# A change to a kernel

A Trainium2 kernel in Tile. Each change is traced through the code before it is run; then its result is given, and at the end why.

## The inputs

From the reference program:

~~~python
D_MODEL = 1024
BATCH = 1
SEQ = 1024
DEPTH = 1
DEC_BATCH = 8
DEC_SEQ = 1
PAST_LEN = 4096
PAGE_SIZE = 128
EXPAND = 2
D_MIX = EXPAND * D_MODEL
C_A = 3 * D_MIX // 8
HD_A = 64
H_A = C_A // HD_A
PATTERNS = ((128, 1), (512, 4), (2048, 16))
MAX_WINDOW = 2048
DIL_BLOCK = 128
C_B = D_MIX // 4
G_B = 8
SGU_CHUNK = 128
C_C = D_MIX - C_A - C_B
K_C = 128
H_C = C_C // K_C
V_C = C_C // H_C
HG_CHUNK = 16
SPLITS = (C_A,) * 4 + (C_B,) * 3 + (C_C,) * 4
N_IN = sum(SPLITS)
EPS = 1e-6
F32 = jnp.float32
kernel_name = 'hybrid_dilated_sgu_hgrn2_step'
_first_inputs = setup_inputs
_narrow_inputs = setup_inputs
_drawn_inputs = setup_inputs
def setup_inputs(seed: int = 0) -> dict:
    key = jax.random.key(seed)
    ks = jax.random.split(key, 18)
    nrm = jax.random.normal
    wbuf = min(MAX_WINDOW, PAST_LEN)
    return {
        'x_prompt': nrm(ks[0], (BATCH, SEQ, D_MODEL), F32),
        'x_sample': nrm(ks[1], (DEC_BATCH, DEC_SEQ, D_MODEL), F32),
        'cache_k': nrm(ks[2], (DEPTH, DEC_BATCH, wbuf, H_A, HD_A), F32),
        'cache_v': nrm(ks[3], (DEPTH, DEC_BATCH, wbuf, H_A, HD_A), F32),
        'state_hgrn': 0.5 * nrm(ks[4], (DEPTH, DEC_BATCH, H_C, K_C, V_C), F32),
        'norm_g': 1.0 + 0.02 * nrm(ks[5], (DEPTH, D_MODEL), F32),
        'w_in': nrm(ks[6], (DEPTH, D_MODEL, N_IN), F32) * D_MODEL ** -0.5,
        'q_norm_g': 1.0 + 0.02 * nrm(ks[7], (DEPTH, C_A), F32),
        'k_norm_g': 1.0 + 0.02 * nrm(ks[8], (DEPTH, C_A), F32),
        'sgu_ln_g': 1.0 + 0.02 * nrm(ks[9], (DEPTH, C_B), F32),
        'sgu_ln_b': 0.02 * nrm(ks[10], (DEPTH, C_B), F32),
        'sgu_w': nrm(ks[11], (DEPTH, G_B, SGU_CHUNK, SGU_CHUNK), F32) * SGU_CHUNK ** -0.5,
        'sgu_b': 0.02 * nrm(ks[12], (DEPTH, G_B, SGU_CHUNK), F32),
        'hgrn_lb_logits': 0.5 * nrm(ks[13], (DEPTH, C_C), F32),
        'hgrn_norm_g': 1.0 + 0.02 * nrm(ks[14], (DEPTH, C_C), F32),
        'w_out': nrm(ks[15], (DEPTH, D_MIX, D_MODEL), F32) * D_MIX ** -0.5,
    }
def setup_inputs(seed=0):
    import zlib
    import numpy as np
    out = dict(_first_inputs(seed))
    spreads = {}
    factors = {}
    for name, (base, spread) in spreads.items():
        noise = np.random.default_rng([zlib.crc32(name.encode()), seed]).standard_normal(out[name].shape)
        drawn = base * np.exp(spread * noise) if base else spread * noise
        out[name] = jnp.asarray(drawn.astype(out[name].dtype))
    for name, factor in factors.items():
        out[name] = (out[name] * factor).astype(out[name].dtype)
    return out
def setup_inputs(seed=0):
    out = dict(_narrow_inputs(seed))
    wider = {'q_norm_g': 12.0,
     'k_norm_g': 3.28,
     'sgu_ln_g': 3.24,
     'sgu_ln_b': 3.06,
     'sgu_b': 11.83,
     'hgrn_norm_g': 8.73}
    for name, times in wider.items():
        mean = out[name].mean()
        out[name] = (mean + times * (out[name] - mean)).astype(out[name].dtype)
    return out
def setup_inputs(seed=0):
    import zlib
    import numpy as np
    out = dict(_drawn_inputs(seed))
    spreads = {}
    factors = {'q_norm_g': 5.29}
    for name, (base, spread) in spreads.items():
        noise = np.random.default_rng([zlib.crc32(name.encode()), seed]).standard_normal(out[name].shape)
        drawn = base * np.exp(spread * noise) if base else spread * noise
        out[name] = jnp.asarray(drawn.astype(out[name].dtype))
    for name, factor in factors.items():
        out[name] = (out[name] * factor).astype(out[name].dtype)
    return out
~~~

## The kernel

This version passes the check below. Parts that the changes do not touch are left out, as marked.

~~~python
from contextlib import ExitStack
import numpy as np
import concourse.bass as bass
import concourse.tile as tile
from concourse import mybir
F32 = mybir.dt.float32
F32R = mybir.dt.float32r
BF16 = mybir.dt.bfloat16
U8 = mybir.dt.uint8
AF = mybir.ActivationFunctionType
ALU = mybir.AluOpType
AX = mybir.AxisListType
PSUM = bass.MemoryType.PSUM
DRAM = bass.MemoryType.DRAM
P = 128
D = 1024
KD = D // P
S = 1024
NT = S // P
NS = 8
L = S + NS
TC = L // 3
NW = 256
HA = 12
E = 64
CB = 512
HC = 6
EPS = 1e-6
WB = 2048
OFF_Q, OFF_K, OFF_V, OFF_AZ = 0, 768, 1536, 2304
OFF_BU, OFF_BV, OFF_BZ = 3072, 3584, 4096
OFF_CQ, OFF_CF, OFF_CI, OFF_CZ = 4608, 5376, 6144, 6912
LEVELS = (32, 8, 2)
RUNS = ((0, 1, 3), (3, 3, 1), (4, 2, 2))
NEG = -3.0e38
BIG = 3.0e38
LIM = 43.0
N_BIG, N_S2, N_S2B, N_PQ, N_W, N_WL, N_GT, N_RAW, N_E = 16, 6, 2, 5, 4, 4, 2, 6, 3
def _count(d):
    d = np.asarray(d)
    c = ((d >= 0) & (d <= 128)).astype(np.float32)
    c += ((d >= 0) & (d <= 512) & (d % 4 == 0))
    c += ((d >= 0) & (d <= 2048) & (d % 16 == 0))
    return c.astype(np.float32)
def shape_constants():
    i = np.arange(P)
    o = np.arange(NT)
    c = {}
    c["ident"] = np.eye(P, dtype=np.float32)
    tok = 4 * (i % 32) + i // 32
    cm = np.zeros((P, NT, P), np.float32)
# ... lines 52 to 59 left out
    for li, w in enumerate(LEVELS[1:]):
        for blk, (k, q) in enumerate(((0, 1), (1, 2), (2, 3), (1, 3), (0, 2), (0, 3))):
            t = (4 * w * np.arange(8 // w)[:, None] + q * w + np.arange(w)[None, :]).reshape(-1)
            o = 96 + 96 * li + 16 * blk
            lm[:, o:o + 16] = np.tile((i[:, None] % 32 // (4 * w) == t // (4 * w)) & (i[:, None] // w % 4 == k), 2)
# ... lines 65 to 75 left out
def hybrid_step(tc, ins, outs, parts=("A", "D", "B", "C", "O"), dbg=None):
# ... lines 77 to 81 left out
    def mm(out, lhsT, rhs, start, stop):
        nc.tensor.matmul(out, lhsT=lhsT, rhs=rhs, start=start, stop=stop)
    with tc.tile_pool(name="const", bufs=1) as cp, tc.tile_pool(name="sb", bufs=1) as sb, \
            tc.tile_pool(name="ps", bufs=1, space=PSUM) as pm:
        def wk(nm, shape=(P, L), dt=F32):
            return sb.tile(list(shape), dt, tag="big", name=nm, bufs=N_BIG)
        def inp(nm, shape=(P, L), dt=F32):
            return sb.tile(list(shape), dt, tag="big", name=nm, bufs=N_BIG)
        def s2(nm, dt=F32, shape=(P, 512)):
            return sb.tile(list(shape), dt, tag="s2", name=nm, bufs=N_S2)
        def ee(nm, shape=(P, 512), dt=F32):
            return sb.tile(list(shape), dt, tag="e", name=nm, bufs=N_E)
        def s2b(nm, dt=F32, shape=(P, 512)):
            return sb.tile(list(shape), dt, tag="s2b", name=nm, bufs=N_S2B)
        def pq(nm, shape=(P, 512), dt=F32):
            return sb.tile(list(shape), dt, tag="pq", name=nm, bufs=N_PQ)
        def small(nm, n, p=P, dt=F32, bufs=2, tag=None):
            return sb.tile([p, n], dt, tag=tag or f"sm{n}", name=nm, bufs=bufs)
        def psum(tag, nm, bufs, n=512):
            return pm.tile([P, n], F32, tag=tag, name=nm, bufs=bufs)
        def p_proj(nm):
            return psum("proj", nm, 2)
        def p_tr(nm):
            return psum("tr", nm, 1)
        def p_st(nm):
            return psum("st", nm, 4)
        def p_pv(nm):
            return psum("pv", nm, 1)
        def p_dk(nm):
            return psum("tr", nm, 1)
        def p_big(nm):
            return psum("st", nm, 4)
        tc.keep_in_program_order(nc.scalar.preload_act_table_set("natural_log_exp_and_others"))
        def gate(dst, ps, nm):
            t = small(nm, TC, tag="gt", bufs=N_GT)
            nc.vector.tensor_scalar(dst, ps, -LIM, None, ALU.max)
            nc.scalar.activation(t, dst, AF.Exp, scale=-1.0)
            nc.scalar.activation(t, t, AF.Ln, bias=1.0)
            nc.scalar.activation(t, t, AF.Exp, scale=-1.0)
            nc.vector.tensor_tensor(dst, dst, t, ALU.mult)
        def rstd(out, ss, scale, tmp, t2):
            nc.vector.tensor_scalar(tmp, ss, scale, EPS, ALU.mult, ALU.add)
            nc.scalar.activation(out, tmp, AF.Ln)
            nc.scalar.activation(out, out, AF.Exp, scale=-0.5)
            nc.vector.tensor_tensor(t2, out, out, ALU.mult)
            nc.vector.scalar_tensor_tensor(tmp, tmp, -0.5, t2, ALU.mult, ALU.mult)
            nc.vector.scalar_tensor_tensor(out, tmp, 1.5, out, ALU.add, ALU.mult)
        ident = cp.tile([P, P], F32, name="ident")
        nc.scalar.dma_start(ident, ins["ident"])
        ones = cp.tile([P, P], F32, name="ones")
        nc.gpsimd.memset(ones, 1.0)
        eps = cp.tile([P, 1], F32, name="eps")
        nc.vector.memset(eps, EPS)
        tiny = cp.tile([P, 1], F32, name="tiny")
        nc.vector.memset(tiny, 1.0e-37)
        ysT = cp.tile([P, 2 * KD, NS], F32, name="ysT")
# ... lines 138 to 140 left out
        def load_w(cols, nm):
            blk = []
            for i in range(KD // 2):
                hi = sb.tile([P, 2, NW], F32R, tag="whi", name=f"wh_{nm}_{i}", bufs=N_W)
                lo = sb.tile([P, 2, NW], F32R, tag="wlo", name=f"wl_{nm}_{i}", bufs=N_WL)
                raw = sb.tile([P, 2, NW], F32, tag="raw", name=f"wr_{nm}_{i}", bufs=N_RAW)
# ... lines 147 to 154 left out
        hs = cp.tile([P, KD, NS], F32, name="hs")
        h_t = [[sb.tile([P, 4, L], F32R, tag="h", name=f"h{w}{j}", bufs=4) for j in range(2)] for w in range(2)]
        def h_sl(w, k, sl):
            return h_t[w][k // 4][:, k % 4, sl]
# ... lines 159 to 191 left out
        def wsl(blk, k, a, b):
            hi, lo, _ = blk[k // 2]
            return hi[:, k % 2, a:b], lo[:, k % 2, a:b]
        def proj_nat(blk, t, out):
            for k in range(KD):
                whi, wlo = wsl(blk, k, 0, NW)
                sl = slice(t * P, (t + 1) * P)
                mm(out, h_sl(0, k, sl), whi, k == 0, False)
                mm(out, h_sl(0, k, sl), wlo, False, False)
                mm(out, h_sl(1, k, sl), whi, False, k == KD - 1)
        def rows8(ps, K, i0=0, n=None):
            n = n or len(K)
            for i, (rows, w) in enumerate(K, i0):
                g = 32 * (i % 4)
                mm(ps[g:g + NS, :NW], rows, w, i < 4, i >= n - 4)
        def add_groups(dst, ps):
            nc.scalar.copy(dst, ps[32:32 + NS, :NW])
            for g in (64, 96, 0):
                nc.vector.tensor_tensor(dst, ps[g:g + NS, :NW], dst, ALU.add)
        def proj_nat_s(blk, nm):
            ps = p_proj(f"pss_{nm}")
            rows8(ps, [(hs[:, k, :], blk[k // 2][2][:, k % 2, :]) for k in range(KD)])
            dst = small(f"sd_{nm}", NW, NS, tag="sdst")
            add_groups(dst, ps)
            return dst
        def proj_T(blk, a, c, out):
            for k in range(KD):
                whi, wlo = wsl(blk, k, a, a + P)
                sl = slice(c * TC, (c + 1) * TC)
                mm(out, whi, h_sl(0, k, sl), k == 0, False)
                mm(out, whi, h_sl(1, k, sl), False, False)
                mm(out, wlo, h_sl(0, k, sl), False, k == KD - 1)
        new_k, new_v = (outs[n][0, 0].rearrange("s h e -> s (h e)") for n in ("o_kp", "o_vp"))
        masks = sb.tile([P, 2, NT, P], BF16, tag="mask", name="masks", bufs=1)
# ... lines 226 to 229 left out
        qkg = cp.tile([P, 2, 6], F32, name="qkg")
# ... lines 231 to 272 left out
        def s_out(n):
            return outs[n][0, :, 0].rearrange("b h e -> b (h e)")
        VW = 2 * (E + 1)
        def v_proj(sp):
            blk = load_w([(OFF_V + sp * NW, NW)], f"v{sp}")
            st = proj_nat_s(blk, f"v{sp}")
            V = []
# ... lines 280 to 306 left out
        def v_far(p):
            vr = pq(f"vf{p}", (P, 4, P))
            nc.sync.dma_start(vr, v_d[:, p * P:(p + 1) * P].rearrange("(k r) c -> k r c", r=4))
            fh = ee(f"fh{p}", (P, 4, VW), F32R)
            fl = (pq if p % 2 else ee)(f"fl{p}", (P, 4, P), F32R)
            nc.gpsimd.memset(fh.rearrange("p t (h e) -> p t h e", h=2)[:, :, :, E].bitcast(F32), 1.0)
            hi = fh.rearrange("p a (h e) -> p a h e", h=2)[:, :, :, 0:E]
            src = vr.rearrange("p a (h e) -> p a h e", h=2)
            nc.scalar.copy(hi, src)
            nc.gpsimd.tensor_tensor(fl.rearrange("p a (h e) -> p a h e", h=2), src, hi.bitcast(F32), ALU.subtract)
            return fh, fl
        def az_proj(sp):
            blk = load_w([(OFF_AZ + sp * NW, NW)], f"az{sp}")
            Z = [inp(f"az{sp}_{j}") for j in range(2)]
            for j in range(2):
                for c in range(3):
                    ps = p_proj(f"paz{sp}_{j}_{c}")
                    proj_T(blk, j * P, c, ps[:, :TC])
                    gate(Z[j][:, c * TC:(c + 1) * TC], ps[:, :TC], f"azt{sp}_{j}_{c}")
                nc.scalar.copy(ysT[:, 2 * sp + j, :], Z[j][:, S:L])
            return Z
        def qk_layout(p, nats):
            T = {(n, h): wk(f"{n}{p}_{h}", (P if n in ("KK", "QQ") else E + 1, S), F32R)
# ... lines 330 to 356 left out
        GROUPS = ([[(0, 0, 4)], [(3, 3, 1), (1, 1, 3)], [(2, 2, 2)]],
                  [[(4, 4, 4)], None, [(7, 7, 1), (5, 5, 3)], [(6, 6, 2), (3, 4, 1)]])
        def attn_head(p, h, tiles, V, F, z):
# ... lines 360 to 362 left out
            for qc in range(2):
                M = small(f"M{p}_{h}_{qc}", 12, tag="M")
# ... lines 365 to 376 left out
                M = M[:, 8:12] if qc else M[:, 0:8:2]
# ... lines 378 to 382 left out
            for qc in range(2):
# ... lines 384 to 386 left out
                for gi, parts in enumerate(groups):
# ... lines 388 to 390 left out
                    if parts is None:
# ... lines 392 to 395 left out
                        o = 512
                    else:
                        for kb, q0, nb in parts:
                            qs = slice(q0 * P, (q0 + nb) * P)
                            c0 = (q0 - 4 * qc) * P
                            prods.append((slice(o, o + nb * P), slice(kb * P, (kb + 1) * P), [QQ[:, qs], Q1[:, qs]],
                                          vh[:, kb], vl[:, kb], lambda m, c0=c0, n=nb * P: pv[0:m, c0:c0 + n]))
                            o += nb * P
                    for cols, ks, (qa, qb), _, _, _ in prods:
                        mm(st[:, cols], KK[:, ks], qa, True, False)
                        mm(st[:, cols], K1[:, ks], qb, False, True)
                    plo = s2(f"pl{nm}", F32R)
                    nc.scalar.activation(st[:, :o], st[:, :o], AF.Exp)
                    if parts is None:
                        s3 = st.rearrange("p (r j) -> p r j", r=4)
                        nc.vector.scalar_tensor_tensor(s3, s3, BIG, cmask[:, None, 5 * P:6 * P].to_broadcast([P, 4, P]),
                                                       ALU.min, ALU.mult)
                    elif parts[-1][0] == 3:
                        for c, m in ((0, P), (2 * P, 2 * P)):
                            n = 2 * P - c // 2
                            nc.vector.scalar_tensor_tensor(st[:, c:c + n], st[:, c:c + n], BIG, cmask[:, m:m + n],
                                                           ALU.min, ALU.mult)
                    else:
                        m0 = P if len(parts) == 1 else 0
                        nc.vector.scalar_tensor_tensor(st[:, :o], st[:, :o], BIG, cmask[:, m0:m0 + o], ALU.min, ALU.mult)
                    phi = s2(f"ph{nm}", F32R)
                    nc.scalar.copy(phi[:, :o], st[:, :o])
                    nc.vector.tensor_tensor(plo[:, :o], st[:, :o], phi[:, :o].bitcast(F32), ALU.subtract)
                    for i, (cols, _, _, v, l, out) in enumerate(prods):
                        v1 = v[:, h * (E + 1):(h + 1) * (E + 1)]
                        mm(out(E + 1), v1, phi[:, cols], gi == 0 and i == 0, False)
                        mm(out(E), l[:, h * E:(h + 1) * E], phi[:, cols], False, False)
                        mm(out(E + 1), v1, plo[:, cols], False, gi == len(groups) - 1 and i == len(prods) - 1)
                r = slice(h * E, (h + 1) * E)
                cs = slice(qc * 512, qc * 512 + 512)
                nc.scalar.copy(den[qc][E + 32 * h:E + 32 * h + 1, :], pv[E:E + 1, :])
                zv = z[r, cs].rearrange("p (b i r) -> p b r i", b=4, r=4)
                nc.vector.tensor_tensor(zv, zv, pv4[0:E], ALU.mult)
        def attn_core(p, nats, V, z, tiles=None):
            tiles = tiles or qk_layout(p, nats)
            F = v_far(p)
            for h in range(2):
                attn_head(p, h, tiles[h], V, F, z)
            return p, z
        def normalise(p, z):
            for qc in range(2):
                cs = slice(qc * 512, qc * 512 + 512)
                pb = p_big(f"pb{p}_{qc}")
                mm(pb, sel, den[qc], True, True)
                nc.scalar.activation(pb, pb, AF.Ln)
                nc.scalar.activation(pb, pb, AF.Exp, scale=-1.0)
                zv = z[:, cs].rearrange("p (b i r) -> p b r i", b=4, r=4)
                nc.vector.tensor_tensor(zv, zv, pb.rearrange("p (b r i) -> p b r i", b=4, r=4), ALU.mult)
            nc.sync.dma_start(y_d[p * P:(p + 1) * P, :], z[:, :S])
# ... lines 450 to 454 left out
        def attention():
            done = None
            for sp in range(3):
# ... lines 458 to 461 left out
                V = v_proj(sp)
                Z = az_proj(sp)
# ... lines 464 to 469 left out
        osT = cp.tile([P, HC, NS], F32, name="osT")
        zsT = cp.tile([P, HC, NS], F32, name="zsT")
        gn = cp.tile([P, HC], F32, name="gn")
        tc.keep_in_program_order(nc.scalar.dma_start(gn, ins["hgrn_norm_g"][0].rearrange("(h v) -> v h", v=P)))
        lb = cp.tile([P, HC], F32, name="lb")
        lb1 = cp.tile([P, HC], F32, name="lb1")
# ... lines 476 to 485 left out
        def c_proj_qf(h):
            blk = load_w([(OFF_CQ + h * P, P), (OFF_CF + h * P, P)], f"cqf{h}")
            f, q, kk = inp(f"f{h}"), inp(f"q{h}"), inp(f"k{h}")
            for j, dst in ((1, kk), (0, q)):
                for c in range(3):
                    ps = p_proj(f"pc{h}_{j}_{c}")
                    proj_T(blk, j * P, c, ps[:, :TC])
                    cs = slice(c * TC, (c + 1) * TC)
                    if j == 0:
                        gate(q[:, cs], ps[:, :TC], f"qt{h}_{c}")
                    else:
                        nc.scalar.activation(kk[:, cs], ps[:, :TC], AF.Exp, scale=-1.0)
                if j == 1:
                    nc.vector.tensor_scalar(kk, kk, 2.0 ** 62, None, ALU.min)
                    nc.scalar.activation(f, kk, AF.Ln, bias=1.0)
                    nc.scalar.activation(f, f, AF.Exp, scale=-1.0)
                    for c in range(3):
                        cs = slice(c * TC, (c + 1) * TC)
                        t = small(f"ft{h}_{c}", TC, tag="gt", bufs=N_GT)
                        nc.vector.scalar_tensor_tensor(t, kk[:, cs], 1.0, f[:, cs], ALU.add, ALU.mult)
                        nc.vector.scalar_tensor_tensor(f[:, cs], t, 2.0, f[:, cs], ALU.subtract, ALU.mult)
            nc.vector.scalar_tensor_tensor(kk, kk, lb1[:, h:h + 1], f, ALU.mult, ALU.mult)
            nc.scalar.activation(f, f, AF.Identity, scale=lb1[:, h:h + 1], bias=lb[:, h:h + 1])
            qw = small(f"qs{h}", 5 * NS, tag="qs", bufs=2)
            nc.gpsimd.memset(qw[:, 3 * NS:], 0.0)
            qs = qw[:, 0:3 * NS].rearrange("p (a b) -> p a b", a=3)
            for i, x in enumerate((q, f, kk)):
                nc.scalar.copy(qs[:, i, :], x[:, S:L])
            return q, f, kk, qw
        def c_proj_i(hp):
            blk = load_w([(OFF_CI + hp * NW, NW)], f"ci{hp}")
            st = proj_nat_s(blk, f"ci{hp}")
            nc.sync.dma_start(qkv_d[3, :, hp * NW:(hp + 1) * NW], st)
            V = [inp(f"V{hp}_{j}", (P, NT, P)) for j in range(2)]
            for g in range(4):
                ps = p_proj(f"pi{hp}_{g}").rearrange("p (a b) -> p a b", a=2)
                for j in range(2):
                    proj_nat(blk, 2 * g + j, ps[:, j, :])
                for j in range(2):
                    nc.scalar.copy(V[j][:, 2 * g:2 * g + 2, :], ps[:, :, j * P:(j + 1) * P])
            return V
        def c_proj_z(hp):
            blk = load_w([(OFF_CZ + hp * NW, NW)], f"cz{hp}")
            Z = [inp(f"cz{hp}_{j}") for j in range(2)]
            for j in range(2):
                for c in range(3):
                    ps = p_proj(f"pcz{hp}_{j}_{c}")
                    proj_T(blk, j * P, c, ps[:, :TC])
                    gate(Z[j][:, c * TC:(c + 1) * TC], ps[:, :TC], f"czt{hp}_{j}_{c}")
            for j in range(2):
                nc.scalar.copy(zsT[:, 2 * hp + j, :], Z[j][:, S:L])
            return Z
        def levels(nm, b, q, f, G, H):
            T = []
            for li, w in enumerate(LEVELS):
                n = 64 // w
                t = s2(f"T{nm}_{li}", shape=(P, 640))
                K = t[:, 0:256]
                Q = t[:, 256:640].rearrange("p (b n w) -> p b n w", b=6, w=w)
                g3, h3 = (x[:, b].rearrange("p (n w) -> p n w", w=w) for x in (G, H))
                g4, q4 = (x[:, b].rearrange("p (n j w) -> p j n w", j=4, w=w) for x in (G, q))
                nc.vector.tensor_tensor(K.rearrange("p (n w) -> p n w", w=w), g3[:, :, w - 1:w].to_broadcast([P, 4 * n, w]),
                                        h3, ALU.subtract)
                nc.vector.tensor_tensor(Q[:, 0:3], g4[:, 1:4], g4[:, 0:3, :, w - 1:w].to_broadcast([P, 3, n, w]), ALU.subtract)
                nc.scalar.activation(t[:, 0:448], t[:, 0:448], AF.Exp)
                dec = small(f"dec{nm}_{li}", 2 * n, tag="dec").rearrange("p (j n) -> p j n", j=2)
                nc.scalar.copy(dec, Q[:, 0:2, :, w - 1])
                nc.vector.tensor_tensor(Q[:, 0:3], Q[:, 0:3], q4[:, 1:4], ALU.mult)
                nc.vector.tensor_tensor(Q[:, 3], Q[:, 2], dec[:, 1, :, None].to_broadcast([P, n, w]), ALU.mult)
                nc.vector.tensor_tensor(Q[:, 4:6], Q[:, 1:4:2], dec[:, 0:1, :, None].to_broadcast([P, 2, n, w]), ALU.mult)
                T.append((K.rearrange("p (c s) -> p c s", c=2), t[:, 256:640].rearrange("p (b c s) -> p c b s", b=6, c=2)))
            last = ee(f"T{nm}_q", (P, 8, 48))
            nc.scalar.copy(last[:, :, 0:32], q[:, b].rearrange("p (g s) -> p g s", s=32))
            nc.vector.tensor_tensor(last[:, :, 32:], *(x[:, b].rearrange("p (g n t) -> p g n t", g=8, t=2)[:, :, :, 1]
                                                       for x in (f, q)), ALU.mult)
            return T, last
        def c_head(h, q, f, kk, qw, V, z, At, lmask, dmask):
            G, eG, H = (wk(f"{n}{h}") for n in ("G", "eG", "H"))
            nc.scalar.activation(H[:, :S], kk[:, :S], AF.Ln, bias=tiny)
            nc.vector.tensor_scalar(G[:, :S], f[:, :S], 2.0 ** -63, None, ALU.max)
            nc.scalar.activation(G[:, :S], G[:, :S], AF.Ln)
            for c in range(NT):
                cs = slice(c * P, (c + 1) * P)
                nc.vector.tensor_tensor_scan(G[:, cs], ones, G[:, cs], 0.0, ALU.mult, ALU.add)
                if c % 4 == 3:
                    cs = slice((c - 3) * P, (c + 1) * P)
                    nc.vector.tensor_tensor(H[:, cs], G[:, cs], H[:, cs], ALU.subtract)
            nc.scalar.activation(eG[:, :S], G[:, :S], AF.Exp)
            eL = small(f"eL{h}", NT)
            nc.vector.tensor_copy(eL, eG[:, :S].rearrange("p (c s) -> p c s", s=P)[:, :, P - 1])
            G3 = G[:, :S].rearrange("p (c s) -> p c s", s=P)
            nc.vector.tensor_tensor(eG[:, :S], eG[:, :S], q[:, :S], ALU.mult)
            S0 = None
            for half in range(2):
                b = slice(half * 512, half * 512 + 512)
                pk = p_st(f"pk{h}_{half}")
                ki = ee(f"ki{h}_{half}")
                for c in range(4):
                    ks, g = slice(c * P, (c + 1) * P), 4 * half + c
                    nc.scalar.activation(ki[:, ks], H[:, g * P:(g + 1) * P], AF.Exp, scale=-1.0, bias=G3[:, g, P - 1:P])
                    nc.tensor.transpose(pk[:, ks], ki[:, ks], ident)
                kT = s2b(f"kT{h}_{half}")
                nc.scalar.copy(kT, pk)
                po = p_pv(f"po{h}_{half}")
                for c0 in (0, 2):
                    g0 = half * 4 + c0
                    T, last = levels(f"{h}_{g0}", slice(g0 * P, (g0 + 2) * P), q, f, G, H)
                    la = p_big(f"lv{h}_{g0}")
                    l0, l1, l2 = la[:, 0:192].rearrange("p (c x) -> p c x", c=2), la[:, 192:288], la[:, 288:384]
                    lt = la[:, 384:480].rearrange("p (c x) -> p c x", c=2)
                    ls2 = p_st(f"ls{h}_{g0}")[:, 0:256].rearrange("p (c v) -> p c v", c=2)
                    for c2 in range(2):
                        for r in range(3):
                            ks = slice(32 * r, 32 * r + 32)
                            K, Q = T[0]
                            for o, b0, n in ((0, 0, 1), (32, 4, 2)) if r == 0 else ((0, 0, 2), (64, 3, 1)) if r == 1 else ((0, 0, 3),):
                                mm(l0[ks, c2, o:o + 32 * n], K[:, c2, ks], Q[:, c2, b0:b0 + n, :], True, True)
                        for lv, (K, Q) in ((l1, T[1]), (l2, T[2])):
                            lv = lv.rearrange("p (b c x) -> p b c x", b=6, c=2)
                            for r in range(4):
                                ks = slice(32 * r, 32 * r + 32)
                                mm(lv[ks, :, c2, :], K[:, c2, ks], Q[:, c2, :, 8 * r:8 * r + 8], True, True)
                        g = g0 + c2
                        for r in range(4):
                            ks = slice(32 * r, 32 * r + 32)
                            mm(lt[ks, c2, :], kk[:, g * P + 32 * r:g * P + 32 * r + 32], last[:, 4 * c2 + r, :], True, True)
                        mm(ls2[:, c2, :], kT[:, (c0 + c2) * P:(c0 + c2 + 1) * P], V[:, g, :], True, True)
                    A, C = At[g0 // 2 % 2]
                    A3, C3 = A.rearrange("p (c s) -> p c s", c=2), C.rearrange("p (c s) -> p c s", c=2)
                    for w, lv, o in ((LEVELS[1], l1, 96), (LEVELS[2], l2, 192)):
                        C4 = C.rearrange("p (n j w) -> p j n w", j=4, w=w)
                        for blk, j, nb in RUNS:
                            d = lv[:, 16 * blk:16 * (blk + nb)].rearrange("p (j n w) -> p j n w", j=nb, w=w)
                            m = lmask[:, o + 16 * blk:o + 16 * (blk + nb)].rearrange("p (j n w) -> p j n w", j=nb, w=w)
                            nc.vector.copy_predicated(C4[:, j:j + nb], m.bitcast(U16), d)
# ... lines 621 to 649 left out
        def to_columns(rows, nm):
            sb_ = pq(f"{nm}s", (P, 2, P))
            nc.scalar.copy(sb_, rows[:, 0:256].rearrange("p (a b) -> p a b", a=2))
            pt = p_tr(nm)
            for i in range(2):
                nc.tensor.transpose(pt[:, i * P:(i + 1) * P], sb_[:, i, :], ident)
            return pt[:, 0:256].rearrange("p (b c) -> p b c", c=32)
        def c_step(h, q, f, kk, qw):
            qs = qw[:, 0:3 * NS].rearrange("p (a b) -> p a b", a=3)
            pd = p_tr(f"pd{h}")
            for b4 in range(2):
                bs = slice(4 * b4, 4 * b4 + 4)
                vb, ss = (pq(f"{n}{h}_{b4}", (P, 4, P)) for n in ("vb", "ss"))
                nc.sync.dma_start(vb, qkv_d[3, bs, h * P:(h + 1) * P].partition_broadcast(P))
                nc.sync.dma_start(ss, st_in[h][:, bs])
                nc.vector.tensor_tensor(vb, vb, qs[:, 2, bs, None].to_broadcast([P, 4, P]), ALU.mult)
                nc.vector.tensor_tensor(ss, ss, qs[:, 1, bs, None].to_broadcast([P, 4, P]), ALU.mult)
                nc.vector.tensor_tensor(ss, ss, vb, ALU.add)
                nc.sync.dma_start(st_new[h][:, bs], ss)
                for b_ in range(4):
                    b = 4 * b4 + b_
                    mm(pd[32 * b_:32 * b_ + 32, b4 * P:(b4 + 1) * P], qw[:, b:b + 32], ss[:, b_, :], True, True)
            nc.scalar.copy(osT[:, h, :], to_columns(pd, f"pdt{h}s")[:, :, 0])
        def hgrn():
            cm = sb.tile([P, 1024], F32, tag="mask", name="cmat", bufs=1)
            lmask, dmask = cm[:, 640:856].bitcast(BF16), cm[:, 856:872].bitcast(BF16)
            nc.gpsimd.dma_start(lmask, ins["lmask"])
            nc.gpsimd.dma_start(dmask, ins["dmask"])
            nc.gpsimd.memset(cm[:, 512:640], 0.0)
            At = [(cm[:, 256 * j:256 * j + 256], cm[:, 512 + 64 * j:576 + 64 * j]) for j in range(2)]
            for hp in range(3):
                V = c_proj_i(hp)
                a = c_proj_qf(2 * hp)
                Z = c_proj_z(hp)
                c_head(2 * hp, *a, V[0], Z[0], At, lmask, dmask)
                c_step(2 * hp, *a)
                decode(2 * hp)
                a = c_proj_qf(2 * hp + 1)
                c_head(2 * hp + 1, *a, V[1], Z[1], At, lmask, dmask)
                c_step(2 * hp + 1, *a)
                decode(2 * hp + 1)
            n = HC * NS
            sq = pq("ssq", (P, n))
            nc.scalar.activation(sq, osT.rearrange("p h b -> p (h b)"), AF.Square)
            pn = p_tr("pns")
            mm(pn[:, :n], ones, sq, True, True)
            nc.scalar.activation(sq, pn[:, :n], AF.Ln, scale=1.0 / P, bias=eps)
            nc.scalar.activation(sq, sq, AF.Exp, scale=-0.5)
            nc.vector.tensor_tensor(osT, osT, sq.rearrange("p (h b) -> p h b", b=NS), ALU.mult)
            nc.vector.tensor_tensor(osT, osT, gn[:, :, None].to_broadcast([P, HC, NS]), ALU.mult)
            nc.vector.tensor_tensor(ysT[:, 10:16, :], osT, zsT, ALU.mult)
        def sgu():
            triu = small("triu", P, bufs=1, tag="kg")
            nc.scalar.dma_start(triu, ins["triu"])
            wn = wk("wn", (P, 8, P))
            nc.scalar.dma_start(wn, ins["sgu_w"][0].rearrange("g t s -> t g s"))
            for j in range(2):
# ... lines 707 to 709 left out
                g4 = slice(4 * j, 4 * j + 4)
                nc.vector.tensor_tensor(wn[:, g4, :], ps, triu[:, None, :].to_broadcast([P, 4, P]), ALU.mult)
            lnw = small("lnw", 8, tag="M").rearrange("p (a c) -> p a c", a=2)
            nc.scalar.dma_start(lnw[:, 0, :], ins["sgu_ln_g"][0].rearrange("(c p) -> p c", p=P))
            nc.scalar.dma_start(lnw[:, 1, :], ins["sgu_ln_b"][0].rearrange("(c p) -> p c", p=P))
            bT = s2("bT", shape=(P, 4, P))
            for g in range(8):
                nc.scalar.dma_start(bT[(g % 2) * E:(g % 2) * E + E, g // 2, :],
                                    ins["sgu_b"][:, g, :].partition_broadcast(E)[:, 0, :])
            rs = p_tr("rs").rearrange("p (a b) -> p a b", a=4)
            for hf in range(2):
                mm(rs[hf * E:(hf + 1) * E], ones[:, 0:E], wn[:, hf:8:2, :], True, True)
            for ct in range(4):
                nc.vector.scalar_tensor_tensor(bT[:, ct, :], rs[:, ct, :], lnw[:, 1, ct:ct + 1], bT[:, ct, :], ALU.mult, ALU.add)
            vraw = [inp(f"vraw{g}", (P, 2, CB)) for g in range(4)]
            v_s = s2b("v_s", shape=(NS, CB))
            st6 = small("st6", NT * 12, bufs=1, tag="dsc").rearrange("p (t a b) -> p t a b", t=NT, a=2)
            for j in range(2):
# ... lines 728 to 768 left out
            U = []
# ... lines 770 to 800 left out
        for nm in ("dcnt",):
            cns[nm] = cp.tile(list(ins[nm].shape), F32, name=nm)
            tc.keep_in_program_order(nc.scalar.dma_start(cns[nm], ins[nm]))
        def decode(p):
            ROWS = ((P, 1920, 1), (96, 1536, 4), (96, 0, 16))
            ch = slice(p * P, (p + 1) * P)
            def dk(nm, shape=(P, 4, P)):
                return pq(nm, shape)
            def rows(cache, new, bb, nm):
                for kind, (n, r0, step) in enumerate(ROWS):
                    t = dk(f"{nm}{p}_{bb}_{kind}")
                    src = cache[0].rearrange("b r h e -> r b (h e)")[r0:r0 + n * step, 4 * bb:4 * bb + 4, ch]
                    nc.sync.dma_start(t[0:n], src[0:n * step:step])
                    if kind == 1:
                        nc.sync.dma_start(t[n:n + 1], new[None, 4 * bb:4 * bb + 4, ch])
                        n += 1
                    yield kind, n, t
            scw = small(f"dsc{p}", 138, bufs=1, tag="dsc").rearrange("p (k a) -> p k a", k=3)
            sc = scw[:, :, 0:16]
            nc.gpsimd.memset(sc, NEG)
            nc.gpsimd.memset(scw[:, :, 16:], 0.0)
            for bb in range(2):
                qb = dk(f"dqb{p}_{bb}")
                nc.sync.dma_start(qb, qkv_d[0, 4 * bb:4 * bb + 4, ch].partition_broadcast(P))
                for kind, n, t in rows(ins["cache_k"], qkv_d[1], bb, "dk"):
                    nc.vector.tensor_tensor(t[0:n], t[0:n], qb[0:n], ALU.mult)
                    nc.vector.tensor_reduce(sc[0:n, kind, 8 * bb:8 * bb + 8], t[0:n].rearrange("p b (h e) -> p (b h) e", e=E),
                                            AX.X, ALU.add)
            mx = small(f"dmx{p}", 32, bufs=1, tag="dmx")
            nc.vector.tensor_reduce(mx[:, 0:16], sc.rearrange("p k a -> p a k"), AX.X, ALU.max)
            pt = p_dk(f"pmx{p}")
            nc.tensor.transpose(pt[0:16, 0:P], mx[:, 0:16], ident)
            mb = small(f"dmb{p}", P + 1, 16, bufs=1, tag="row")
            nc.vector.tensor_reduce(mb[:, P:], pt[0:16, 0:P], AX.X, ALU.max)
            nc.vector.tensor_copy(mb[:, 0:P], mb[:, P:].to_broadcast([16, P]))
            pt2 = p_dk(f"pmb{p}")
            nc.tensor.transpose(pt2[:, 0:16], mb[:, 0:P], ident[0:16, 0:16])
            nc.vector.tensor_tensor(sc, sc, pt2[:, None, 0:16].to_broadcast([P, 3, 16]), ALU.subtract)
            nc.scalar.activation(sc, sc, AF.Exp)
            nc.vector.tensor_tensor(sc, sc, cns["dcnt"][:, :, None].to_broadcast([P, 3, 16]), ALU.mult)
            nc.vector.tensor_reduce(mx[:, 16:32], sc.rearrange("p k a -> p a k"), AX.X, ALU.add)
            pd = p_dk(f"pdn{p}")
            mm(pd[:, 0:16], ones, mx[:, 16:32], True, True)
            nc.vector.reciprocal(mx[:, 16:32], pd[:, 0:16])
            pa = p_dk(f"pda{p}")
            for bb in range(2):
                for kind, n, t in rows(ins["cache_v"], qkv_d[2], bb, "dv"):
                    for b in range(4):
                        mm(pa[32 * b:32 * b + 32, bb * P:(bb + 1) * P], scw[0:n, kind, 8 * bb + 2 * b:8 * bb + 2 * b + 32],
                           t[0:n, b, :], kind == 0, kind == 2)
            pt = to_columns(pa, f"pdt{p}")
            for h in range(2):
                r = slice(h * E, (h + 1) * E)
                nc.vector.tensor_tensor(mx[r, 0:NS], pt[r, :, h], mx[r, 16 + h:32:2], ALU.mult)
            nc.vector.tensor_tensor(ysT[:, p, :], ysT[:, p, :], mx[:, 0:NS], ALU.mult)
        def out_proj(U):
            w_o = ins["w_out"][0].rearrange("(k p) n -> p k n", p=P)
            y_p, y_s = outs["o_yp"][0], outs["o_ys"].rearrange("b o d -> (b o) d")
            KO = 2 * KD
            order = [0, 1, 2, 3, 4, 5, 10, 11, 12, 13, 14, 15, 6, 7, 8, 9]
            def load_wo(nb):
                W = []
                if nb % 2:
                    wh, wl = (sb.tile([P, KO, NW], F32R, tag="h", name=f"wo{n}{nb}", bufs=4) for n in "hl")
                for i in range(8):
                    if nb % 2:
                        hi, lo = wh[:, 2 * i:2 * i + 2, :], wl[:, 2 * i:2 * i + 2, :]
                    else:
                        if i % 2 == 0:
                            wh, wl = (wk(f"wo{n}{nb}_{i}", (P, 4, NW), F32R) for n in "hl")
                        hi, lo = (w[:, 2 * (i % 2):2 * (i % 2) + 2, :] for w in (wh, wl))
                    raw = sb.tile([P, 2, NW], F32, tag="raw", name=f"wro_{nb}_{i}", bufs=N_RAW)
                    k0 = order[2 * i]
                    nc.sync.dma_start(raw, w_o[:, k0:k0 + 2, nb * NW:(nb + 1) * NW])
                    nc.scalar.copy(hi, raw)
                    (nc.vector if nb else nc.gpsimd).tensor_tensor(lo, raw, hi.bitcast(F32), ALU.subtract)
                    W += [(hi[:, j, :], lo[:, j, :], raw[:, j, :]) for j in range(2)]
                return W
            y_v = y_d.rearrange("(k p) s -> p k s", p=P)
            YT = [s2(f"y{i}", shape=(P, 4, P)) if i < 6 else ee(f"y{i}", (P, 4, P)) for i in range(8)]
            for i, y in enumerate(YT):
                nc.sync.dma_start(y, y_v[:, 4 * (i % 3):4 * (i % 3) + 4, (i // 3) * P:(i // 3 + 1) * P])
            W0 = load_wo(0)
            yb = [sb.tile([P, 8, 4, P], F32, tag="h", name=f"yb{j}", bufs=4) for j in range(2)]
            for a, b in ((8, 9), (9, 12), (12, 15), (15, 16), (16, 18), (18, 21), (21, 24)):
                o, ts_ = (a - 8) % 8, slice(a // 3 * P, (a // 3 + 1) * P)
                y = yb[(a - 8) // 8]
                nc.sync.dma_start(y[:, o:o + b - a].rearrange("p a k s -> p (a k) s"),
                                  y_v[:, 4 * (a % 3):4 * (a % 3) + 4 * (b - a), ts_])
                YT += [y[:, o + c] for c in range(b - a)]
            def out_s(nb, ps):
                cs = slice(nb * NW, (nb + 1) * NW)
                xr, xq = (small(f"x{n}{nb}", NW, NS, tag="sdst") for n in "sq")
                nc.sync.dma_start(xr, x_s[:, cs])
                add_groups(xq, ps)
                nc.vector.tensor_tensor(xr, xr, xq, ALU.add)
                nc.sync.dma_start(y_s[:, cs], xr)
            W = W0
            for nb in range(4):
# ... lines 900 to 902 left out
                for t in range(NT):
# ... lines 904 to 907 left out
                    K = []
                    for piece in range(4):
                        yh = sb.tile([P, 4, P], F32R, tag="whi", name=f"yh{nb}_{t}_{piece}", bufs=N_W)
                        yl = sb.tile([P, 4, P], F32R, tag="wlo", name=f"yl{nb}_{t}_{piece}", bufs=N_WL)
# ... lines 912 to 934 left out
                W = Wn
# ... lines 936 to 939 left out
        if "B" in parts:
            U = sgu()
        if "O" in parts:
            out_proj(U)
_INS = ["x_prompt", "x_sample", "cache_k", "cache_v", "state_hgrn", "norm_g", "w_in", "q_norm_g", "k_norm_g",
        "sgu_ln_g", "sgu_ln_b", "sgu_w", "sgu_b", "hgrn_lb_logits", "hgrn_norm_g", "w_out"]
_OUTS = [("o_yp", (1, 1024, 1024)), ("o_ys", (8, 1, 1024)), ("o_kp", (1, 1, 1024, 12, 64)),
         ("o_vp", (1, 1, 1024, 12, 64)), ("o_ks", (1, 8, 1, 12, 64)), ("o_vs", (1, 8, 1, 12, 64)),
         ("o_sgu", (1, 8, 1, 512)), ("o_hp", (1, 1, 6, 128, 128)), ("o_hs", (1, 8, 6, 128, 128))]
def kernel(**inputs):
# ... lines 950 to 955 left out
    ins = {n: nc.dram_tensor(f"in_{n}_dram", a.shape, mybir.dt.from_np(a.dtype), kind="ExternalInput").ap()
           for n, a in data.items()}
    outs = {n: nc.dram_tensor(f"out_{n}_dram", s, F32, kind="ExternalOutput").ap() for n, s in _OUTS}
# ... lines 959 to 963 left out
~~~

## The check

Each version is built for the chip and then run in the instruction-level simulator with its race detector on. The run must end, and the outputs must be finite and agree with the reference within bounds. A version can fail by a data race, a semaphore race, a deadlock, NaN or inf, wrong values, a read of memory that it has not written, or a refusal by the build. The simulator fills memory that was never written with NaN and refuses most reads of bytes that still belong to an earlier tile. Tile gives a tile its slot at its first write; tiles of one tag take their slots in the order in which the code first writes them, while other ready work may be reordered; a deadlock over slots is found when the kernel is built. The race detector takes semaphore waits and drains, with what follows from them, as order. Queue order serves between TensorE's matmuls and transposes, except in the row-tile case below; on another engine it does not order a compute instruction's write after an earlier compute instruction's read, whatever the distance. It also counts as data races, when nothing orders them, two engines on one PSUM bank and 32-partition quadrant, reads included; two matmuls from different row tiles of one tiling mode into one bank and quadrant; and two Pool instructions in which different Q7 cores both read or both write the same 16 partitions, the cores being counted from each operand's start partition. A wait on an engine's compute instruction covers its earlier compute instructions. Most reads of SBUF or PSUM bytes last written under another tensor's name are refused, padding included.

## Change 1, to the kernel above

~~~diff
--- before.py
+++ after.py
@@ -35,7 +35,7 @@
 NEG = -3.0e38
 BIG = 3.0e38
 LIM = 43.0
-N_BIG, N_S2, N_S2B, N_PQ, N_W, N_WL, N_GT, N_RAW, N_E = 16, 6, 2, 5, 4, 4, 2, 6, 3
+N_BIG, N_S2, N_S2B, N_PQ, N_W, N_WL, N_GT, N_RAW, N_E = 16, 3, 2, 5, 4, 4, 2, 6, 3
 def _count(d):
     d = np.asarray(d)
     c = ((d >= 0) & (d <= 128)).astype(np.float32)
@@ -404,7 +404,8 @@
                     for cols, ks, (qa, qb), _, _, _ in prods:
                         mm(st[:, cols], KK[:, ks], qa, True, False)
                         mm(st[:, cols], K1[:, ks], qb, False, True)
-                    plo = s2(f"pl{nm}", F32R)
+                    pl2 = s2(f"pl{nm}", F32R, (P, 2, 512))
+                    plo, phi = pl2[:, 0], pl2[:, 1]
                     nc.scalar.activation(st[:, :o], st[:, :o], AF.Exp)
                     if parts is None:
                         s3 = st.rearrange("p (r j) -> p r j", r=4)
@@ -418,7 +419,6 @@
                     else:
                         m0 = P if len(parts) == 1 else 0
                         nc.vector.scalar_tensor_tensor(st[:, :o], st[:, :o], BIG, cmask[:, m0:m0 + o], ALU.min, ALU.mult)
-                    phi = s2(f"ph{nm}", F32R)
                     nc.scalar.copy(phi[:, :o], st[:, :o])
                     nc.vector.tensor_tensor(plo[:, :o], st[:, :o], phi[:, :o].bitcast(F32), ALU.subtract)
                     for i, (cols, _, _, v, l, out) in enumerate(prods):
@@ -535,40 +535,42 @@
             for j in range(2):
                 nc.scalar.copy(zsT[:, 2 * hp + j, :], Z[j][:, S:L])
             return Z
-        def levels(nm, b, q, f, G, H):
+        def levels(nm, b, q, G, H):
             T = []
             for li, w in enumerate(LEVELS):
-                n = 64 // w
-                t = s2(f"T{nm}_{li}", shape=(P, 640))
-                K = t[:, 0:256]
-                Q = t[:, 256:640].rearrange("p (b n w) -> p b n w", b=6, w=w)
+                n = P // w
+                t = s2(f"T{nm}_{li}", shape=(P, 1280))
+                K = t[:, 0:512]
+                Q = t[:, 512:1280].rearrange("p (b n w) -> p b n w", b=6, w=w)
                 g3, h3 = (x[:, b].rearrange("p (n w) -> p n w", w=w) for x in (G, H))
                 g4, q4 = (x[:, b].rearrange("p (n j w) -> p j n w", j=4, w=w) for x in (G, q))
                 nc.vector.tensor_tensor(K.rearrange("p (n w) -> p n w", w=w), g3[:, :, w - 1:w].to_broadcast([P, 4 * n, w]),
                                         h3, ALU.subtract)
                 nc.vector.tensor_tensor(Q[:, 0:3], g4[:, 1:4], g4[:, 0:3, :, w - 1:w].to_broadcast([P, 3, n, w]), ALU.subtract)
-                nc.scalar.activation(t[:, 0:448], t[:, 0:448], AF.Exp)
-                dec = small(f"dec{nm}_{li}", 2 * n, tag="dec").rearrange("p (j n) -> p j n", j=2)
+                nc.scalar.activation(t[:, 0:896], t[:, 0:896], AF.Exp)
+                dec = small(f"dec{nm}_{li}", 2 * n, tag="dec", bufs=1).rearrange("p (j n) -> p j n", j=2)
                 nc.scalar.copy(dec, Q[:, 0:2, :, w - 1])
                 nc.vector.tensor_tensor(Q[:, 0:3], Q[:, 0:3], q4[:, 1:4], ALU.mult)
                 nc.vector.tensor_tensor(Q[:, 3], Q[:, 2], dec[:, 1, :, None].to_broadcast([P, n, w]), ALU.mult)
                 nc.vector.tensor_tensor(Q[:, 4:6], Q[:, 1:4:2], dec[:, 0:1, :, None].to_broadcast([P, 2, n, w]), ALU.mult)
-                T.append((K.rearrange("p (c s) -> p c s", c=2), t[:, 256:640].rearrange("p (b c s) -> p c b s", b=6, c=2)))
+                T.append((K.rearrange("p (c s) -> p c s", c=4), t[:, 512:1280].rearrange("p (b c s) -> p c b s", b=6, c=4)))
+            return T
+        def lasts(nm, b, q, f):
             last = ee(f"T{nm}_q", (P, 8, 48))
             nc.scalar.copy(last[:, :, 0:32], q[:, b].rearrange("p (g s) -> p g s", s=32))
             nc.vector.tensor_tensor(last[:, :, 32:], *(x[:, b].rearrange("p (g n t) -> p g n t", g=8, t=2)[:, :, :, 1]
                                                        for x in (f, q)), ALU.mult)
-            return T, last
-        def c_head(h, q, f, kk, qw, V, z, At, lmask, dmask):
+            return last
+        def c_head(h, q, f, kk, qw, V, z, At, lmask, dmask, rmask):
             G, eG, H = (wk(f"{n}{h}") for n in ("G", "eG", "H"))
             nc.scalar.activation(H[:, :S], kk[:, :S], AF.Ln, bias=tiny)
             nc.vector.tensor_scalar(G[:, :S], f[:, :S], 2.0 ** -63, None, ALU.max)
             nc.scalar.activation(G[:, :S], G[:, :S], AF.Ln)
-            for c in range(NT):
-                cs = slice(c * P, (c + 1) * P)
-                nc.vector.tensor_tensor_scan(G[:, cs], ones, G[:, cs], 0.0, ALU.mult, ALU.add)
-                if c % 4 == 3:
-                    cs = slice((c - 3) * P, (c + 1) * P)
+            for c in range(0, NT, 2):
+                cs = slice(c * P, (c + 2) * P)
+                nc.vector.tensor_tensor_scan(G[:, cs], rmask, G[:, cs], 0.0, ALU.mult, ALU.add)
+                if c % 4 == 2:
+                    cs = slice((c - 2) * P, (c + 2) * P)
                     nc.vector.tensor_tensor(H[:, cs], G[:, cs], H[:, cs], ALU.subtract)
             nc.scalar.activation(eG[:, :S], G[:, :S], AF.Exp)
             eL = small(f"eL{h}", NT)
@@ -587,9 +589,10 @@
                 kT = s2b(f"kT{h}_{half}")
                 nc.scalar.copy(kT, pk)
                 po = p_pv(f"po{h}_{half}")
+                T = levels(f"{h}_{half}", b, q, G, H)
                 for c0 in (0, 2):
                     g0 = half * 4 + c0
-                    T, last = levels(f"{h}_{g0}", slice(g0 * P, (g0 + 2) * P), q, f, G, H)
+                    last = lasts(f"{h}_{g0}", slice(g0 * P, (g0 + 2) * P), q, f)
                     la = p_big(f"lv{h}_{g0}")
                     l0, l1, l2 = la[:, 0:192].rearrange("p (c x) -> p c x", c=2), la[:, 192:288], la[:, 288:384]
                     lt = la[:, 384:480].rearrange("p (c x) -> p c x", c=2)
@@ -599,12 +602,12 @@
                             ks = slice(32 * r, 32 * r + 32)
                             K, Q = T[0]
                             for o, b0, n in ((0, 0, 1), (32, 4, 2)) if r == 0 else ((0, 0, 2), (64, 3, 1)) if r == 1 else ((0, 0, 3),):
-                                mm(l0[ks, c2, o:o + 32 * n], K[:, c2, ks], Q[:, c2, b0:b0 + n, :], True, True)
+                                mm(l0[ks, c2, o:o + 32 * n], K[:, c0 + c2, ks], Q[:, c0 + c2, b0:b0 + n, :], True, True)
                         for lv, (K, Q) in ((l1, T[1]), (l2, T[2])):
                             lv = lv.rearrange("p (b c x) -> p b c x", b=6, c=2)
                             for r in range(4):
                                 ks = slice(32 * r, 32 * r + 32)
-                                mm(lv[ks, :, c2, :], K[:, c2, ks], Q[:, c2, :, 8 * r:8 * r + 8], True, True)
+                                mm(lv[ks, :, c2, :], K[:, c0 + c2, ks], Q[:, c0 + c2, :, 8 * r:8 * r + 8], True, True)
                         g = g0 + c2
                         for r in range(4):
                             ks = slice(32 * r, 32 * r + 32)
@@ -662,9 +665,10 @@
                 vb, ss = (pq(f"{n}{h}_{b4}", (P, 4, P)) for n in ("vb", "ss"))
                 nc.sync.dma_start(vb, qkv_d[3, bs, h * P:(h + 1) * P].partition_broadcast(P))
                 nc.sync.dma_start(ss, st_in[h][:, bs])
-                nc.vector.tensor_tensor(vb, vb, qs[:, 2, bs, None].to_broadcast([P, 4, P]), ALU.mult)
-                nc.vector.tensor_tensor(ss, ss, qs[:, 1, bs, None].to_broadcast([P, 4, P]), ALU.mult)
-                nc.vector.tensor_tensor(ss, ss, vb, ALU.add)
+                for b_ in range(4):
+                    b = 4 * b4 + b_
+                    nc.scalar.activation(vb[:, b_], vb[:, b_], AF.Copy, scale=qs[:, 2, b:b + 1])
+                    nc.vector.scalar_tensor_tensor(ss[:, b_], ss[:, b_], qs[:, 1, b:b + 1], vb[:, b_], ALU.mult, ALU.add)
                 nc.sync.dma_start(st_new[h][:, bs], ss)
                 for b_ in range(4):
                     b = 4 * b4 + b_
@@ -676,16 +680,19 @@
             nc.gpsimd.dma_start(lmask, ins["lmask"])
             nc.gpsimd.dma_start(dmask, ins["dmask"])
             nc.gpsimd.memset(cm[:, 512:640], 0.0)
+            rmask = cm[:, 872:1000].bitcast(BF16)
+            nc.gpsimd.memset(rmask, 1.0)
+            nc.gpsimd.memset(rmask.rearrange("p (c s) -> p c s", c=2)[:, :, 0:1], 0.0)
             At = [(cm[:, 256 * j:256 * j + 256], cm[:, 512 + 64 * j:576 + 64 * j]) for j in range(2)]
             for hp in range(3):
                 V = c_proj_i(hp)
                 a = c_proj_qf(2 * hp)
                 Z = c_proj_z(hp)
-                c_head(2 * hp, *a, V[0], Z[0], At, lmask, dmask)
+                c_head(2 * hp, *a, V[0], Z[0], At, lmask, dmask, rmask)
                 c_step(2 * hp, *a)
                 decode(2 * hp)
                 a = c_proj_qf(2 * hp + 1)
-                c_head(2 * hp + 1, *a, V[1], Z[1], At, lmask, dmask)
+                c_head(2 * hp + 1, *a, V[1], Z[1], At, lmask, dmask, rmask)
                 c_step(2 * hp + 1, *a)
                 decode(2 * hp + 1)
             n = HC * NS
@@ -877,7 +884,7 @@
                     W += [(hi[:, j, :], lo[:, j, :], raw[:, j, :]) for j in range(2)]
                 return W
             y_v = y_d.rearrange("(k p) s -> p k s", p=P)
-            YT = [s2(f"y{i}", shape=(P, 4, P)) if i < 6 else ee(f"y{i}", (P, 4, P)) for i in range(8)]
+            YT = [s2(f"y{i}", shape=(P, 2, 4, P))[:, j] for i in range(3) for j in range(2)] + [ee(f"y{i}", (P, 4, P)) for i in (6, 7)]
             for i, y in enumerate(YT):
                 nc.sync.dma_start(y, y_v[:, 4 * (i % 3):4 * (i % 3) + 4, (i // 3) * P:(i // 3 + 1) * P])
             W0 = load_wo(0)
~~~

### Trace

1. The diff, hunk by hunk.
 - Constants: `N_S2` goes from 6 to 3.
 - `attn_head`: two `s2` tiles of 512 columns become one `(P, 2, 512)` tile, with `plo` and `phi` as its halves.
 - `levels`: it works on 512 columns and three `(P, 1280)` tiles; `dec` has `bufs=1`; `lasts` is split off.
 - `c_head`: the scan covers 256 columns with `rmask`, `levels` is called once per half, and matmul operands are indexed by `c0 + c2`.
 - `c_step`: per-sample `activation` Copy and `scalar_tensor_tensor` replace three wide vector operations.
 - `hgrn`: `rmask` sits in `cm[:, 872:1000]` and is filled by two memsets.
 - `out_proj`: `YT` is built from `s2(..., shape=(P, 2, 4, P))[:, j]`.

2. Space of tag `s2`. Before, the largest tile was 640 fp32, so 6 x 2560 = 15360 bytes. Now it is 1280 fp32, so 3 x 5120 = 15360 bytes. `dec` was 64 fp32 x 2 and is now 128 fp32 x 1, both 512 bytes. No growth follows.

3. Attention pair. `pl2[:, 0]` and `pl2[:, 1]` are `[P, 512]` views in F32R. `nc.scalar.copy(phi[:, :o], st[:, :o])` writes the second half, and the vector subtract reads it and writes the first. The matmuls read only `cols` below `o`. Both halves are written before they are read, under one tile name. Three slots hold three groups, as the six slots held three pairs.

4. `levels` sizes. For w = 32, 8, 2, `n = P // w` gives 4, 16, 64, and `b` spans 512 columns.
 - `g3` has 512/w = 4n groups, which matches `to_broadcast([P, 4 * n, w])`.
 - `g4` has 512/(4w) = n groups of four runs.
 - `Q` has 768 = 6 x n x w columns. Q blocks 0 to 2 end at 512 + 384 = 896, the end of the `Exp` range. Blocks 3 to 5 are written by the products that follow.
 - In the view `(b c s)` with c=4, s is 32, and each 128-token chunk gives n*w/4 = 32 columns. `Q[:, c0 + c2, ...]` therefore picks chunk 0..3 of the half, and `K[:, c0 + c2, ks]` picks 128-column chunks.
 With c0=2, c2=1 the index is 3, which is in bounds.

5. Slots in `c_head`. Does the second half's first T tile wait on something later? Its K subtract waits for the reads of the first half's `T[0]`, whose last matmuls are at c0=2, written earlier in the code. In the printed lines, three live tiles fit three slots. Lines 621 to 649 are left out, and whether they take an `s2` tile between the two c0 trips is not shown. `dec` with one buffer makes each copy wait for earlier vector reads, which depend on nothing later.

6. Scan. `cm[:, 872:1000].bitcast(BF16)` is 256 elements, after `dmask`, which ends at 872, and inside 1024. The first memset writes 1.0 everywhere; the second writes 0.0 at elements 0 and 128. Both are Pool writes from partition 0, so core k stays on its own 16 partitions. State at element 128 is 0 x state + G, a restart. G is at least ln(2^-63) = -43.7 per step, so the state is finite and 0 x state is 0. The bf16 constants are exact, and the Trainium skill says VectorE computes in fp32 internally. H is formed at c=2 for 0:512 and at c=6 for 512:1024, after both scans of each half.

7. `c_step`. `qs[:, 2, b:b + 1]` and `qs[:, 1, b:b + 1]` are `[P, 1]` SBUF scalars, written by `nc.scalar.copy(qs[:, i, :], ...)`. The result is ss*f + v*kk, the previous formula. The ScalarE page of the Trainium skill allows a per-partition scale, and copy is in every table set. ScalarE writes each `vb[:, b_]` before VectorE reads it, and the tracked dependency carries a wait.

8. `out_proj`. The comprehension is `[s2(f"y{i}", shape=(P, 2, 4, P))[:, j] for i in range(3) for j in range(2)]`. Is the `s2` call made once per i or once per (i, j)? The element expression is evaluated for every pair: (0,0), (0,1), (1,0), (1,1), (2,0), (2,1). That is six calls and six separate tiles, each with only one half used. The names repeat, but each call requests its own tile.

9. Slots for those six. The loop `for i, y in enumerate(YT)` writes them by DMA:
 - i=0 takes slot 0, i=1 slot 1, i=2 slot 2.
 - i=3, the first quarter of token block 1 (`i // 3` = 1, `i % 3` = 0), needs a fourth slot of tag `s2`. It must wait until one of the tiles of `YT[0]`, `YT[1]` and `YT[2]` is released.
 - i=4 and i=5 wait likewise for the other two.

10. When are the tiles of `YT[0]`, `YT[1]` and `YT[2]` released? `YT` holds 24 pieces, three per token block t: eight from this list, and sixteen from `yb` through `YT += [...]`. They are loaded once, before `for nb in range(4)`. Inside, `for t in range(NT)` makes `yh{nb}_{t}_{piece}` and `yl{nb}_{t}_{piece}` afresh for each nb. The split tiles rotate through four slots (`N_W`, `N_WL`), so they cannot hold values from one nb to the next. Each nb therefore reads the pieces again. Lines 912 to 934, which hold the reads, are left out; the printed names and the single load are what show the reuse. The last reads of `YT[0]`, `YT[1]` and `YT[2]` then fall at nb=3, t=0.

11. Could reordering rescue it? Other sync DMAs, such as those of `load_wo(0)`, may pass the blocked one, so block t=0 of nb=0 can run. Block t=1 of nb=0 needs `YT[3]`, which needs the slot of `YT[0]`, `YT[1]` or `YT[2]`, each of which needs nb=3, t=0. That trip's `yh3_0_*` tiles share tag `whi` with `yh0_1_*`, and tiles of one tag are first written in code order. So nb=3, t=0 cannot come before nb=0, t=1. The cycle closes on every schedule. Before the change, six slots held six tiles for the whole phase.

12. Neighbouring bytes. Each `[:, j]` piece is `[P, 4, P]`, the shape the DMA writes, so neither shape nor an unwritten read intervenes. The two `ee` tiles y6 and y7 stay within three slots.

13. Weighing. The scan, the level tiles and the decode step all close on printed lines. The comprehension asks for six long-lived tiles from a tag of three slots, and the wait for the fourth closes on itself. This is met when the kernel is built, before any value is computed. The unseen part of `c_head` could only add another wait of the same kind. The forecast is a deadlock over slots of `s2` in `out_proj`.

Verdict before the run: it deadlocks (chance of passing: 5 in 100).

### Result

The version deadlocked.

~~~text
DeadlockException: Deadlock detected!
Tile y1_13297 (needed by I-13305, InstDMACopy from kernel.py::889) is waiting for a slot of tag 's2' of pool 'sb' (bufs=3); all of that tag's slots are held by y0_13294, y0_13295, y1_13296.
Tile xr0_6_13857 (needed by I-13858, InstDMACopy from kernel.py::914) is waiting for a slot of tag 'pq' of pool 'sb' (bufs=5); all of that tag's slots are held by xr0_1_13472, xr0_2_13549, xr0_3_13626, xr0_4_13703, xr0_5_13780.
Tile woh2_4_14081 (needed by I-14085, InstTensorCopy from kernel.py::882) is waiting for a slot of tag 'big' of pool 'sb' (bufs=16); all of that tag's slots are held by u0_0_12410, u0_1_12411, u1_0_12852, u1_1_12853, woh0_0_13310, woh0_2_13320, woh0_4_13330, woh0_6_13340, woh2_0_14061, woh2_2_14071, wol0_0_13311, wol0_2_13321, wol0_4_13331, wol0_6_13341, wol2_0_14062, wol2_2_14072.
Tile wro_3_2_14737 (needed by I-14738, InstDMACopy from kernel.py::881) is waiting for a slot of tag 'raw' of pool 'sb' (bufs=6); all of that tag's slots are held by wro_2_4_14083, wro_2_5_14087, wro_2_6_14093, wro_2_7_14097, wro_3_0_14729, wro_3_1_14733.
Tile woh3_14727 (needed by I-14731, InstTensorCopy from kernel.py::882) is waiting for a slot of tag 'h' of pool 'sb' (bufs=4); all of that tag's slots are held by woh1_13359, wol1_13360, yb0_13350, yb1_13351.
If the tiles on a line above must be live at the same time, raise bufs= for their tag or give some of them another tag.
  line 966, in kernel: with tile.TileContext(nc, schedule_with_timeline_sim=True) as tc:
~~~

## Trying a fix

Steps 8 to 11 hold: `y0_13294`, `y0_13295` and `y1_13296` fill the three `s2` slots, and `y1_13297`, the fourth call of `s2`, waits at the DMA. The repair must make each pair tile once and index both halves of it.

~~~diff
--- before.py
+++ after.py
@@ -885,5 +885,6 @@
                 return W
             y_v = y_d.rearrange("(k p) s -> p k s", p=P)
-            YT = [s2(f"y{i}", shape=(P, 2, 4, P))[:, j] for i in range(3) for j in range(2)] + [ee(f"y{i}", (P, 4, P)) for i in (6, 7)]
+            yp = [s2(f"y{i}", shape=(P, 2, 4, P)) for i in range(3)]
+            YT = [yp[i][:, j] for i in range(3) for j in range(2)] + [ee(f"y{i}", (P, 4, P)) for i in (6, 7)]
             for i, y in enumerate(YT):
                 nc.sync.dma_start(y, y_v[:, 4 * (i % 3):4 * (i % 3) + 4, (i // 3) * P:(i // 3 + 1) * P])
~~~

Three `s2` calls now meet three slots, and six DMAs fill disjoint halves of 512 fp32 each; 1024 columns fit under the 1280 of the tag, so no space is added. The pieces keep their shape and order. The other waits in the message follow from the blocked `y1`. The remaining risk is a race or a wrong value in the scan, level or decode changes, which the deadlock kept from being run; on the printed lines those close. Chance of passing: 87 in 100.

The patched version passed the check.

The pass confirms that one `s2` call per pair cures the fault: the six pieces keep their slots while they are live, and no order is added. The patch gives up nothing of the change. Raising `N_S2` to 6 would take 15360 more bytes per partition. The other hunks passed in the same run, none of them tested alone, and the patched version was not run on a chip.

## Why change 1 failed

The deciding rule comes from the check's text and the message: tiles of one tag that must be live together cannot outnumber its slots, because a tile takes its slot at its first write and the tiles of a tag are first written in code order. Before the change, `N_S2` was 6 and `YT` asked for six tiles of that tag, so each piece kept its own slot for the whole phase.

On a chip. The build stops while the instructions are being ordered, so no program exists and nothing reaches a chip.

The trace in hindsight. Step 8 decided it: six calls where three tiles were meant. Step 9 put the block at i=3, where the run stopped. The counts that hold on recount are 15360 bytes before and after for `s2`, 512 for `dec`, 896 as the end of the `Exp` range, 256 elements of `rmask`, and 24 pieces of `YT`.

Step 10 rested on left-out lines for the reads in each nb, and step 11 built on it; the message fits both. Step 5 left the unseen part of `c_head` open, and step 13 guessed that it "could only add another wait", which the printed lines do not support: unseen lines could hold a fault of any kind. The patched version keeps the new `levels`, scan and `c_step` and passes, so under this check those doubts are settled. The trace named no second fault, and the run showed none.

To carry over. When separate tiles are packed into larger ones and the tag's `bufs` is cut to match, count how often the allocating call runs, above all inside a comprehension with two loops. Compare that count with the slots wherever the tiles must be live at the same time; here reads that recur in each trip of an outer loop kept them live.
